# A change to a kernel

A Trainium2 kernel in raw Bass. Each change is traced through the code before it is run; then its result is given, and at the end why.

## The inputs

From the reference program:

~~~python
D_MODEL = 1024
BATCH = 1
SEQ = 512
DEPTH = 2
GRID_W = 64
CTX_LEN = 256
D_FF = 4 * D_MODEL
N_MOD = 6
MLA_HEADS = 8
QK_NOPE = 64
QK_ROPE = 32
QK_DIM = QK_NOPE + QK_ROPE
V_DIM = 64
MLA_WIDTH = MLA_HEADS * V_DIM
Q_LORA = 256
KV_LORA = 128
AXIS_DIM = QK_ROPE // 2
ROPE_THETA = 10000.0
Q_BLOCK = 128
SM_SCALE = 1.0 / math.sqrt(QK_DIM)
CONF_WIDTH = 256
CONF_K = 31
SC_WIDTH = 256
SC_K = 3
MIX_WIDTH = MLA_WIDTH + CONF_WIDTH + SC_WIDTH
Q_END = Q_LORA
KV_START = Q_END
KV_END = KV_START + KV_LORA
ROPE_END = KV_END + QK_ROPE
CONF_END = ROPE_END + 2 * CONF_WIDTH
IN_WIDTH = CONF_END + 3 * SC_WIDTH
EPS = 1e-6
DN_HEADS = 4
DN_DK = 128
DN_DV = 128
DN_CONV = 4
DN_CHUNK = 64
DN_WIDTH = DN_HEADS * DN_DV
POOL_WINDOWS = (2, 4, 8, 16)
POOL_GROUP = 128
POOL_WIDTH = POOL_GROUP * len(POOL_WINDOWS)
SA_HEADS = 4
SA_HEAD_DIM = 128
SA_WIDTH = SA_HEADS * SA_HEAD_DIM
IDX_HEADS = 4
IDX_DIM = 64
TOPK_MAX = 256
NORM_EPS = 1e-6
N_BRANCH = 3
BRANCH_WIDTH = 512
def setup_inputs(seed=0):
    out = dict(first_inputs(seed))
    for name, value in second_inputs(seed + 1).items():
        if name != "x":
            out[name + "_2"] = value
    return out
def setup_inputs(seed=0):
    import zlib
    import numpy as np
    out = dict(_drawn_inputs(seed))
    spreads = {}
    factors = {'g_q': 7.514,
     'conf_dw_b': 5.848,
     'conf_ln_g': 3.876,
     'conf_ln_b': 8.0,
     'norm_g_2': 3.262,
     'gate_b_2': 8.0,
     'dn_onorm_2': 8.0,
     'q_norm_2': 8.0,
     'k_norm_2': 8.0}
    for name, (base, spread) in spreads.items():
        noise = np.random.default_rng([zlib.crc32(name.encode()), seed]).standard_normal(out[name].shape)
        drawn = base * np.exp(spread * noise) if base else spread * noise
        out[name] = jnp.asarray(drawn.astype(out[name].dtype))
    for name, factor in factors.items():
        out[name] = (out[name] * factor).astype(out[name].dtype)
    return out
~~~

## The kernel

This version passes the check below. Parts that the changes do not touch are left out, as marked.

~~~python
import math
from contextlib import ExitStack
import numpy as np
import concourse.bass as bass
from concourse import mybir
L = 2
NH, QD = 8, 96
BIG = 1.0e30
SMALL = -3.0e38
MARK = -3.3e38
SM1 = 1.0 / math.sqrt(96.0)
SM2 = 128.0 ** -0.5
# ... lines 13 to 16 left out
def gate_cols(n, half):
    at = 5452 + 1024 * n + 512 * half
# ... lines 19 to 79 left out
def places(parts):
    at, out = 0, {}
# ... lines 82 to 85 left out
CONSTS = [("ident", 128), ("ut", 128), ("ml", 128), ("mu", 128), ("lev", 7 * 128), ("tri", 128), ("cb", 128),
          ("pc", 64), ("r1c", 4 * 16), ("r1s", 4 * 16), ("rac", 4 * 64), ("ras", 4 * 64),
          ("ric", 4 * 32), ("ris", 4 * 32)]
def constants():
    at, n = places(CONSTS)
    c = np.zeros((128, n), np.float32)
    def put(name, a):
        c[:, at[name][0]:at[name][1]] = np.asarray(a, np.float32).reshape(128, -1)
# ... lines 94 to 105 left out
    put("pc", np.broadcast_to(pc.reshape(1, 64), (128, 64)))
# ... lines 107 to 117 left out
    put("r1c", tiled(np.cos(both)))
    put("r1s", tiled(np.sin(both)))
    for name, dim in (("ra", 128), ("ri", 64)):
        co, si = tables(t, dim)
        put(name + "c", tiled(co))
        put(name + "s", tiled(si))
# ... lines 124 to 137 left out
class Engine:
    def __init__(self, eng, sem, chain, task):
        self.eng, self.sem, self.chain, self.seen, self.task = eng, sem, chain, {}, task
    def wait(self, *toks):
        for t in toks:
            if t is None:
                continue
            if isinstance(t, list):
                self.wait(*t)
                continue
            sem, value = t
            if self.seen.get(sem.name, 0) < value:
                self.seen[sem.name] = value
                self.eng.wait_ge(sem.h, value)
    def __call__(self, make, *waits):
        self.wait(*waits)
        if self.chain:
            self.wait(self.last())
        self.sem.n += 1
        make(self.eng).then_inc(self.sem.h, 1)
        self.task[0].lasts[self.sem.name] = (self.sem, self.sem.n)
        return (self.sem, self.sem.n)
    def quiet(self, make, *waits):
        self.wait(*waits)
        make(self.eng)
    def dma(self, make, sem, *waits):
        self.wait(*waits)
# ... lines 165 to 167 left out
    def last(self):
        return (self.sem, self.sem.n) if self.sem.n else None
class Task:
    def __init__(self, banks, small, st):
        self.gb, self.small, self.st, self.lasts = banks, small, st, {}
class Scope:
    def __init__(self, arena, task):
        self.arena, self.task, self.held = arena, task, []
    def close(self):
        for a, b in self.held:
            self.arena.free(a, b, list(self.task[0].lasts.values()))
        self.held = []
class Arena:
# ... lines 181 to 200 left out
    def free(self, a, b, toks):
        self.holes = sorted(self.holes + [(a, b, toks)], key=lambda h: h[0])
def program(nc, a_wbig, a_wmod, a_x, a_ctx, a_cv, a_cols1, a_cols2, a_rows2, a_const, a_out, stop=None):
# ... lines 204 to 208 left out
    CC, NCC = places(CONSTS)
    units = plan()
    ctx = ExitStack()
    with ctx:
        names = [0]
        arena = Arena((nc.sbuf_base + 31) // 32 * 32, nc.sbuf_top // 32 * 32)
        task = [None]
        def scope():
            return Scope(arena, task)
        whole = scope()
        def sb(shape, dt=f32, stack=None):
# ... lines 220 to 226 stand in the diff
            return Sem(ctx.enter_context(nc.semaphore(name)), name)
        V, A, G, P, S = (Engine(e, sem(n), n in ("s_v", "s_a", "s_g"), task) for e, n in ((nc.vector, "s_v"), (nc.scalar, "s_a"), (nc.gpsimd, "s_g"),
                                                        (nc.tensor, "s_p"), (nc.sync, "s_s")))
        P.eng = Px(P.eng)
        X = sb([128, 4, 1024])
        first = scope()
        XC = sb([128, 2, 1024], stack=first)
        AH, AL = sb([128, 8, 512], f32r), sb([128, 8, 512], f32r)
        NR, NS = 3, 3
        RAW = [sb([128, 1024]) for _ in range(NR)]
        WH = [sb([128, 1024], f32r) for _ in range(NS)]
# ... lines 238 to 246 left out
        half = sb([128, 16])
        def con(name):
            return K[:, CC[name][0]:CC[name][1]]
        def c1(name, i):
            return cols1[:, i, C1[name][0]:C1[name][1]]
# ... lines 252 to 262 left out
        task[0] = main
        def pair():
            sm = task[0].small
            n = next(n for n in sm if n % 2 == 0 and n + 1 in sm and not busy[n] and not busy[n + 1])
# ... lines 267 to 275 left out
        def bank():
            sm = task[0].small
            n = next(n for n in sm if not busy[n])
            sm.remove(n)
            sm.append(n)
            busy[n] = True
            return BK[n], n, list(bfree[n])
        def free_bank(n, *toks):
            busy[n] = False
            bfree[n] = list(toks)
        def run(gen):
            for _ in gen:
                pass
        def both(gen, other, ratio=1.0):
# ... lines 290 to 292 left out
            for _ in gen:
                due += ratio
                while left and due >= 1.0:
                    due -= 1.0
                    task[0] = side
                    left = next(other, "end") != "end"
# ... lines 299 to 301 left out
            if left:
                run(other)
            task[0] = main
            main.small = [4, 5, 6, 7]
            for k_, v_ in side.lasts.items():
                main.lasts[k_] = max(main.lasts.get(k_, v_), v_, key=lambda t: t[1])
# ... lines 308 to 310 left out
        for dst, src in ((SCV[:, :, :], a_cv), (cols1[:, :, :], a_cols1), (K[:, :], a_const)):
            S.dma(lambda e, dst=dst, src=src: e.dma_start(dst, src), s_in1)
        loaded = (s_in1, s_in1.n)
        def load_rest():
            for dst, src in ((XC[:, :, :], a_ctx), (cols2[:, :, :], a_cols2), (rows2[:, :, :], a_rows2),
                             (X[:, :, :], a_x)):
                S.dma(lambda e, dst=dst, src=src: e.dma_start(dst, src), s_in)
            for _ in range(NR):
                fetch()
        offs, at = [], 0
        for u in units:
            offs.append(at)
            at += 128 * u[4] * width(u[5])
# ... lines 324 to 327 left out
        def fetch():
# ... lines 329 to 332 left out
            src = a_wbig[offs[u]:offs[u] + 128 * n].rearrange("(p n) -> p n", p=128)
            dst = RAW[u % NR][:, 0:n]
            parts[u] = S.dma(lambda e: e.dma_start(dst, src), s_raw[u % NR], raw_free[u % NR])
# ... lines 336 to 379 left out
        def gemm(key, mode, act, T, tiles, w, evac, ready):
# ... lines 381 to 384 left out
            for kh in range(tiles // 2):
# ... lines 386 to 392 left out
                for k in range(2):
                    kk = 2 * kh + k
                    P.wait(t1, t2, ready[kk] if isinstance(ready, dict) else ready)
                    for b in range(nb):
                        if kk == 0:
                            P.wait(gfree[task[0].gb[b]])
# ... lines 399 to 422 left out
        def rstd(out, ss, n, inv, eps, *waits):
            t = V(lambda e: e.tensor_scalar(out, ss, inv, eps, ALU.mult, ALU.add), *waits)
            return G(lambda e: e.tensor_tensor(out, out, half[:, 0:n], ALU.pow), t)
        def sumsq(src, junk, out, *waits):
            return A(lambda e: e.activation(junk, src, ACT.Square, accum_out=out), *waits)
        t0 = G(lambda e: e.memset(half[:, :], -0.5))
        for e_ in (V, A, G, P):
            e_.wait(loaded)
        P.wait(t0)
# ... lines 432 to 435 left out
        def fence():
            toks = list(task[0].lasts.values())
            for e_ in (V, A, G, P):
                e_.wait(*toks)
        s_mod = [sem(f"s_mod{n}") for n in range(16)]
        modtok = {}
        def modulation(i, slots, lo, hi):
# ... lines 443 to 445 left out
            free, used = [None] * slots, [None, None]
            got = {}
            bm = c1("b_mod", i)
            def load(j):
                if j < hi:
                    n = j % slots
                    src = a_wmod[(48 * i + j) * 131072:(48 * i + j + 1) * 131072].rearrange("(p n) -> p n", p=128)
                    dst = ring[n][:, :, :].rearrange("p k n -> p (k n)")
                    got[j] = S.dma(lambda e: e.dma_start(dst, src), s_mod[n], free[n])
            def turn(j, a):
                rw = rows[j % 2]
                B, bn, w0 = bank()
                P.wait(a, w0)
# ... lines 459 to 466 left out
            for j in range(lo, hi):
                W, rw = ring[j % slots], rows[j % 2]
                B, bn, w0 = bank()
                P.wait(got[j], scv_ready, w0)
# ... lines 471 to 480 left out
                last = a
# ... lines 482 to 495 left out
        def first_modulation():
# ... lines 497 to 500 left out
            got, free = {}, [None] * 16
            def load(j):
                src = a_wmod[j * 131072:(j + 1) * 131072].rearrange("(p n) -> p n", p=128)
                dst = W[j % 16][:, :, :].rearrange("p k n -> p (k n)")
                got[j] = S.dma(lambda e: e.dma_start(dst, src), s_mod[j % 16], free[j % 16])
# ... lines 506 to 509 left out
            for g in range(6):
                B, bn, w0 = bank()
                P.wait(scv_ready, w0)
                for j in range(4 * g, 4 * g + 4):
                    P.wait(got[j])
# ... lines 515 to 517 left out
                    free[j % 16] = tok
# ... lines 519 to 521 left out
                a = A(lambda e: e.activation(rw[:, :], B[0:2, :], ACT.Copy), tok, used[g % 2])
                free_bank(bn, a)
                B, bn, w0 = bank()
                P.wait(a, w0)
# ... lines 526 to 528 left out
                t = V(lambda e: e.tensor_tensor(MODS[0][:, 4 * g:4 * g + 4, :],
                                                B[:, 0:8].rearrange("p (a b) -> p a b", b=2),
                                                bm[:, 4 * g:4 * g + 4].unsqueeze(2).to_broadcast([128, 4, 2]),
                                                ALU.add), used[g % 2])
                free_bank(bn, t)
                derived(0, 4 * g + 3, t)
            sc.close()
        def store_split(src, k, dst, tmp_free, *waits):
            h, l = dst
            t1 = V(lambda e: e.tensor_copy(h, src), *waits)
            t2 = G(lambda e: e.tensor_tensor(l, src, h.bitcast(f32), ALU.subtract), t1, *waits)
            return [t1, t2]
        def prep(x, nt, scale, shift, stk, afree):
            T = 128 * nt
            A.wait(afree)
            J, jn, w0 = pair()
            tk = None
            for t in range(nt):
                tk = sumsq(x[:, t, :], J[:, :], task[0].st[:, t:t + 1], w0 if t == 0 else None)
            free_pair(jn, [tk])
            r = task[0].st[:, 8:8 + nt]
            tr = rstd(r, task[0].st[:, 0:nt], nt, 1.0 / 1024, 1e-6, tk)
# ... lines 551 to 554 left out
            for k in range(8):
                y, f = xn[k % 2], tm[k % 2]
                a = V(lambda e: e.tensor_tensor(y[:, :, :], x[:, :, 128 * k:128 * k + 128],
                                                r.unsqueeze(2).to_broadcast([128, nt, 128]), ALU.mult),
                      tr, xfree[k % 2])
                B, bn, w0 = bank()
                P.wait(a, w0)
# ... lines 562 to 569 left out
                if shift is None:
                    e1 = A(lambda e: e.activation(f[:, :], B[:, 0:T], ACT.Copy, scale=scale(k)), tok, tfree[k % 2])
                else:
                    e1 = A(lambda e: e.activation(f[:, :], B[:, 0:T], ACT.Identity, bias=shift(k),
                                                  scale=scale(k)), tok, tfree[k % 2])
                free_bank(bn, e1)
                ready[k] = store_split(f[:, :], k, (AH[:, k, 0:T], AL[:, k, 0:T]), None, e1, afree)
                tfree[k % 2] = ready[k]
            return ready
        def row_of(col, stk, *waits):
            row = sb([128, 1024], stack=stk)
            Q, qn, w0 = pair()
            P.wait(w0, *waits)
            P.wait(modtok[0], modtok.get(1))
            for j in range(8):
                tok = P(lambda e: e.matmul(Q[:, 128 * j:128 * j + 128],
                                           col[:, j:j + 1].to_broadcast([128, 128]), ident, start=True, stop=True))
            t = A(lambda e: e.activation(row[:, :], Q[:, :], ACT.Copy), tok)
            free_pair(qn, [t])
            return row, t
        def residual(x, y, nt, row, trow, stk, ready):
            J, jn, w0 = pair()
            for t in range(nt):
                tk = sumsq(y[:, t, :], J[:, :], task[0].st[:, t:t + 1], w0 if t == 0 else None, ready)
            free_pair(jn, [tk])
            r = task[0].st[:, 8:8 + nt]
            tr = rstd(r, task[0].st[:, 0:nt], nt, 1.0 / 1024, 1e-6, tk)
            for t in range(nt):
                a = V(lambda e: e.scalar_tensor_tensor(y[:, t, :], y[:, t, :], r[:, t:t + 1], row[:, :],
                                                       ALU.mult, ALU.mult), tr, trow)
                V(lambda e: e.tensor_tensor(x[:, t, :], x[:, t, :], y[:, t, :], ALU.add), a)
        def rotate(dst, p1, p2, co, si, tmp, waits):
            d1, d2 = dst
            ta, tb, tc, td = tmp
            a = V(lambda e: e.tensor_tensor(ta, p1, co, ALU.mult), *waits)
            b = V(lambda e: e.tensor_tensor(tb, p2, si, ALU.mult))
            c = G(lambda e: e.tensor_tensor(tc, p2, co, ALU.mult), *waits)
            d = G(lambda e: e.tensor_tensor(td, p1, si, ALU.mult))
            u = V(lambda e: e.tensor_tensor(d1, ta, tb, ALU.subtract), a, b, c, d)
            return [u, V(lambda e: e.tensor_tensor(d2, tc, td, ALU.add), c, d)]
        def transposes(out, srcs, waits):
            P.wait(*waits)
            for j, (o, s_) in enumerate(zip(out, srcs)):
                f = (lambda e, o=o, s_=s_: e.transpose(o, s_, ident))
                if j < len(srcs) - 1:
# ... lines 615 to 624 stand in the diff
            nh = (nk + 1) // 2 * 128
            was = task[0].small
            task[0].small = list(range(8))
            kq = {}
            def load_head(h, last):
                b = h % 2
                Q, qn, w0 = pair()
                tok = transposes([Q[0:96, 128 * t:128 * t + 128] for t in range(nt)],
                                 [qtm[:, t, 96 * h:96 * h + 96] for t in range(nt)], [w0])
                eq = A(lambda e: e.activation(QT[b][:, :], Q[0:96, 0:128 * nt], ACT.Copy), tok, free_h[b])
                got, at = [eq], eq
                for k0 in range(0, nk, 4):
                    kn = min(4, nk - k0)
                    base = 512 if k0 == 0 else 0
                    tok = transposes([Q[0:64, base + 128 * j:base + 128 * j + 128] for j in range(kn)],
                                     [ktm[:, k0 + j, 64 * h:64 * h + 64] for j in range(kn)],
                                     [at if k0 else None])
                    at = V(lambda e: e.tensor_copy(KT[b][0:64, 128 * k0:128 * (k0 + kn)],
                                                   Q[0:64, base:base + 128 * kn]), tok, free_h[b], eq)
                    got.append(at)
                if h < 2:
                    for k0 in range(0, nk, 4):
                        kn = min(4, nk - k0)
                        tok = transposes([Q[0:96, 128 * j:128 * j + 128] for j in range(kn)],
                                         [ktm[:, k0 + j, 448:544] for j in range(kn)], [at, eq])
                        at = V(lambda e: e.tensor_copy(KT[b][64:96, 128 * k0:128 * (k0 + kn)],
                                                       Q[64:96, 0:128 * kn]), tok)
                        got.append(at)
                free_pair(qn, [at, eq])
# ... lines 654 to 660 stand in the diff
                    c0, cn = j * nh, min(nh, nk * 128 - j * nh)
                    tok = P(lambda e: e.matmul(Q[:, 512 * j:512 * j + cn], QT[b][:, 128 * t:128 * t + 128],
                                               KT[b][:, c0:c0 + cn], start=True, stop=True))
                free_h[b] = [tok]
                lg = Q.rearrange("p (a n) -> p a n", a=2)[:, :, 0:nh]
# ... lines 666 to 681 stand in the diff
                    ev.append(V(lambda e: e.tensor_copy(PT[m][:, 512:128 * nk], Q[:, 512:128 * nk]), tok, free_t[m]))
                return Q, qn, ev, ri, tn
            def valued(u, job):
                Q, qn, ev, ri, tn = job
                h, t = divmod(u, nt)
                m = u % 2
                P.wait(ev)
                for j in range(nk):
                    tok = P(lambda e: e.matmul(Q[:, 896:960], PT[m][:, 128 * j:128 * j + 128],
                                               Vb[:, j, 64 * h:64 * h + 64], start=(j == 0), stop=(j == nk - 1)))
                free_t[m] = tok
                o = V(lambda e: e.tensor_scalar(Z8[:, t, 64 * h:64 * h + 64], Q[:, 896:960], ri, None, ALU.mult),
# ... lines 694 to 699 stand in the diff
            for u in range(n_u + 2):
# ... lines 701 to 711 stand in the diff
            T = 128 * nt
            t_off = 0 if s else 2
            rope = not s
            sub = scope()
            ready = prep(x, nt, lambda k: SA1S[i][:, 0, k, s:s + 1], lambda k: MODS[i][:, k, s:s + 1], sub, modtok[i])
            z = Z8[:, 0:416 * nt].rearrange("p (t n) -> p t n", t=nt)
            zt = []
            def ev_z(b, B, tok):
                t = A(lambda e: e.activation(z[:, b, 0:416], B[:, 0:416], ACT.Copy), tok)
# ... lines 721 to 730 stand in the diff
            rr = task[0].st[:, 8:16]
            if nt < 4:
                V(lambda e: e.memset(rr, 1.0))
            a = rstd(rr[:, 0:nt], task[0].st[:, 0:nt], nt, 1.0 / 256, 1e-6, tk, V.last())
            b = rstd(rr[:, 4:4 + nt], task[0].st[:, 4:4 + nt], nt, 1.0 / 128, 1e-6, tk, V.last())
            for t in range(nt):
                a1 = V(lambda e: e.tensor_scalar(z[:, t, 0:256], z[:, t, 0:256], rr[:, t:t + 1], None, ALU.mult), a, b)
                a2 = V(lambda e: e.tensor_scalar(z[:, t, 256:384], z[:, t, 256:384], rr[:, 4 + t:5 + t], None,
                                                 ALU.mult), b)
            gq, gkv = c1("g_q", i), c1("g_kv", i)
            zr = []
            for j in range(3):
                if last_ctx and j < 2:
                    continue
                B, bn, w0 = bank()
# ... lines 746 to 748 left out
                zr.append(A(lambda e: e.activation(zT[:, j, 0:T], B[:, 0:T], ACT.Copy, scale=sc), tok))
                free_bank(bn, zr[-1])
            kr = z[:, 0:nt, 384:416]
            if rope:
                kv = kr.rearrange("p t (h a c) -> p t h a c", h=2, a=2)
                tmp = [sb([128, nt, 2, 8], stack=sub) for _ in range(4)]
                co = con("r1c").rearrange("p (t h c) -> p t h c", t=4, h=2)
                si = con("r1s").rearrange("p (t h c) -> p t h c", t=4, h=2)
                krt = rotate((kv[:, :, :, 0, :], kv[:, :, :, 1, :]), kv[:, :, :, 0, :], kv[:, :, :, 1, :], co, si,
                             [x_[:, :, :, :] for x_ in tmp], [zt])
            else:
                krt = zt
            if not last_ctx:
# ... lines 762 to 771 stand in the diff
                    G(lambda e: e.memset(U[:, c, 0:15], 0.0))
                    tz = G(lambda e: e.memset(U[:, c, T + 15:T + 30], 0.0))
                hold = {}
                def ev_cf(b, B, tok):
                    if b < 2:
                        hold[b] = A(lambda e: e.activation(U[:, b, 15:15 + T], B[:, 0:T], ACT.Copy), tok)
                        return [hold[b]]
                    c = b - 2
                    t = A(lambda e: e.activation(gg[:, c, :], B[:, 0:T], ACT.Tanh, scale=0.5), tok)
                    t1 = V(lambda e: e.tensor_scalar(gg[:, c, :], gg[:, c, :], 0.5, 0.5, ALU.mult, ALU.add), t)
# ... lines 782 to 784 left out
                yield from gemm("cf", "FM", (AH, AL), T, 8, 512, ev_cf, ready)
                W = c1("conf_dw_w", i).rearrange("p (c k) -> p c k", c=2)
                db = c1("conf_dw_b", i)
                for c in range(2):
                    t = V(lambda e: e.tensor_scalar(Cv[:, c, :], U[:, c, 0:T], W[:, c, 0:1], db[:, c:c + 1],
                                                    ALU.mult, ALU.add), hold[2 + c], tz)
                    for k in range(1, 31):
                        t = V(lambda e, k=k: e.scalar_tensor_tensor(Cv[:, c, :], U[:, c, k:k + T], W[:, c, k:k + 1],
                                                                    Cv[:, c, :], ALU.mult, ALU.add), t)
                conv_done = t
                for c in range(2):
                    G(lambda e: e.memset(H2[:, c, 0:1], 0.0))
                    tz = G(lambda e: e.memset(H2[:, c, T + 1:T + 2], 0.0))
                hs = {}
                def ev_sc(b, B, tok):
                    if b < 2:
                        hs[b] = A(lambda e: e.activation(H2[:, b, 1:1 + T], B[:, 0:T], ACT.Copy), tok)
# ... lines 802 to 804 left out
                    W3 = c1("sc_dw_w", i).rearrange("p (c k) -> p c k", c=2)
                    c = b - 2
                    t = V(lambda e: e.tensor_scalar(S2[:, c, :], H2[:, c, 0:T], W3[:, c, 0:1], None, ALU.mult),
                          hs[b], tz)
                    for k in range(1, 3):
                        t = V(lambda e, k=k: e.scalar_tensor_tensor(S2[:, c, :], H2[:, c, k:k + T], W3[:, c, k:k + 1],
                                                                    S2[:, c, :], ALU.mult, ALU.add), t)
                    hs[b] = t
                    return [hs[b]]
                yield from gemm("sc", "FM", (AH, AL), T, 8, 512, ev_sc, ready)
                def ev_sb(b, B, tok):
                    hs[b] = V(lambda e: e.tensor_tensor(S2[:, b, :], B[:, 0:T], S2[:, b, :], ALU.mult), tok, hs[b + 2])
                    return [hs[b]]
                adone = yield from gemm("sb", "FM", (AH, AL), T, 8, 256, ev_sb, ready)
            co = con("r1c").rearrange("p (t h c) -> p t h c", t=4, h=2)
            si = con("r1s").rearrange("p (t h c) -> p t h c", t=4, h=2)
            if not last_ctx:
                us = [use("wq"), use("wq")]
                Wq = [RAW[u % NR][:, 0:768].rearrange("p (k n) -> p k n", k=2) for u in us]
                for t in range(nt):
                    Q, qn, w0 = pair()
                    P.wait(parts[us[0]], parts[us[1]], w0, zr)
# ... lines 827 to 830 left out
                    ev = A(lambda e: e.activation(qtm[:, t, :].rearrange("p (a n) -> p a n", a=2),
                                                  Q[:, :].rearrange("p (a n) -> p a n", a=2)[:, :, 0:384], ACT.Copy), tok)
                    free_pair(qn, [ev])
                    if rope:
                        v = qtm[:, t, :].rearrange("p (h n) -> p h n", h=8)[:, :, 64:96]
                        v = v.rearrange("p h (b a c) -> p h b a c", b=2, a=2)
                        rotate((v[:, :, :, 0, :], v[:, :, :, 1, :]), v[:, :, :, 0, :], v[:, :, :, 1, :],
                               co[:, t, :, :].unsqueeze(1).to_broadcast([128, 8, 2, 8]),
                               si[:, t, :, :].unsqueeze(1).to_broadcast([128, 8, 2, 8]),
                               [x_[:, :, :, :] for x_ in rt], [ev, V.last(), G.last()])
                for u in us:
                    release_raw(u, tok)
            V(lambda e: e.tensor_copy(ktm[:, t_off:t_off + nt, 512:544], kr), krt)
            u = use("wkv")
            for t in range(nt):
                Q, qn, w0 = pair()
                P.wait(parts[u], w0, zr)
                for hf in range(2):
                    tok = P(lambda e: e.matmul(Q[:, 512 * hf:512 * hf + 512], zT[:, 2, 128 * t:128 * t + 128],
                                               RAW[u % NR][:, 512 * hf:512 * hf + 512], start=True, stop=True))
                q3 = Q[:, :].rearrange("p (h n) -> p h n", h=8)
                k3 = ktm[:, t_off + t, 0:512].rearrange("p (h n) -> p h n", h=8)
                e1 = A(lambda e: e.activation(k3, q3[:, :, 0:64], ACT.Copy), tok)
                e2 = V(lambda e: e.tensor_copy(Vb[:, t_off + t, :].rearrange("p (h n) -> p h n", h=8),
                                               q3[:, :, 64:128]), tok, e1)
# ... lines 856 to 930 stand in the diff
                def ev(b, B, tok):
                    if b % 2:
                        t = A(lambda e: e.activation(y[:, b, 512 * hf:512 * hf + 512], B[:, :], ACT.Copy), tok)
                    else:
                        t = V(lambda e: e.tensor_copy(y[:, b, 512 * hf:512 * hf + 512], B[:, :]), tok)
                    yt.append(t)
                    return [t]
                yield from gemm(key, "TM", act or (AH, AL), 128 * nt, 8, 512, ev, ready)
            return yt
        def mlp(i, s, x, nt):
            T = 128 * nt
            stk = scope()
# ... lines 943 to 949 left out
            for g in range(4):
                done = {}
                for hf in range(2):
                    def ev(b, B, tok, hf=hf):
# ... lines 954 to 957 left out
                        done[kk] = store_split(q[:, :], kk, (BH[:, kk, :], BL[:, kk, :]), None, c, bfree)
                        rfree[kk % 3] = done[kk]
                        return [a]
                    yield from gemm("w1", "FM", (AH, AL), T, 8, 512, ev, ready)
                for hf in range(2):
                    def ev(b, B, tok, hf=hf, g=g):
# ... lines 964 to 966 left out
                        else:
                            ytok[(b, hf)] = V(lambda e: e.tensor_tensor(y, B[:, :], y, ALU.add), tok, ytok[(b, hf)])
# ... lines 969 to 971 left out
                    bfree = yield from gemm("w2", "TM", (BH, BL), T, 8, 512, ev, done)
            residual(x, Y, nt, row, trow, stk, list(ytok.values()))
            stk.close()
        LN = [sb([128, 2, 256], stack=first) for _ in range(L)]
        def ln_rows():
            for i in range(L):
                B, bn, w0 = bank()
                P.wait(w0)
                for j, name in enumerate(("conf_ln_g", "conf_ln_b")):
                    for c in range(2):
                        col = c1(name, i)[:, c:c + 1].to_broadcast([128, 128])
                        tok = P(lambda e: e.matmul(B[:, 256 * j + 128 * c:256 * j + 128 * c + 128], col, ident,
                                                   start=True, stop=True))
                t = A(lambda e: e.activation(LN[i][:, :, :].rearrange("p a b -> p (a b)"), B[:, :], ACT.Copy), tok)
                free_bank(bn, t)
        def block1():
            first_mod = first_modulation()
            next(first_mod)
            load_rest()
            run(first_mod)
            for e_ in (V, A, G):
                e_.wait((s_in, s_in.n))
            ln_rows()
            for i in range(L):
                stk = scope()
                ktm = sb([128, 6, 544], stack=stk)
                Vb = sb([128, 6, 512], stack=stk)
                own = scope()
                Z8 = sb([128, 1024], stack=own)
                qtm = sb([128, 2, 768], stack=own)
                zsc = scope()
                zT = sb([128, 3, 256], stack=zsc)
                if i == 0:
                    ready = yield from mix1(i, 1, XC, 2, Z8, qtm, ktm, Vb, zT, zsc, False)
                    sub = scope()
# ... lines 1007 to 1010 left out
                    sub.close()
                else:
                    yield from mix1(i, 1, XC, 2, Z8, qtm, ktm, Vb, zT, zsc, True)
                zsc.close()
                own.close()
                if i == 0:
                    start_fill(modulation(0, 4, 24, 48), 0.5)
                own = scope()
                Z8 = sb([128, 2048], stack=own)
                qtm = sb([128, 4, 768], stack=own)
                zsc = scope()
                zT = sb([128, 3, 512], stack=zsc)
                ready = yield from mix1(i, 0, X, 4, Z8, qtm, ktm, Vb, zT, zsc, False)
                own.close()
                stk.close()
                stk = scope()
# ... lines 1027 to 1030 left out
                stk.close()
# ... lines 1032 to 1041 left out
        def silu_psum(dst, B, tok, *waits):
            a = A(lambda e: e.activation(dst, B, ACT.Tanh, scale=0.5), tok, *waits)
# ... lines 1044 to 1046 left out
        def gates(i, n, hf, GT, gt, ready, gfree_):
            bt = hgb[i][:, :]
            def ev_g(b, B, tok):
                c = A(lambda e: e.activation(GT[:, b, :], B, ACT.Tanh, scale=0.5,
                                             bias=bt[:, 8 * n + 4 * hf + b:8 * n + 4 * hf + b + 1]), tok,
# ... lines 1052 to 1067 left out
        def delta_in(i, F, ready):
            sub = scope()
            U = sb([128, 4, 515], stack=sub)
# ... lines 1071 to 1096 left out
        def delta(i, F, SM, SZ, za):
# ... lines 1098 to 1117 left out
            B, bn, w0 = bank()
# ... lines 1119 to 1128 left out
            def mm4(o, lhs, rhs, *waits):
                P.wait(*waits)
# ... lines 1131 to 1135 left out
            def turn4(o, src, *waits):
                return transposes([o[:, 128 * h:128 * h + 128] for h in range(4)], [src[:, h, :] for h in range(4)],
                                  list(waits))
            def rstd_g(out, ss, inv, *waits):
                t = G(lambda e: e.tensor_scalar(out, ss, inv, 1e-6, ALU.mult, ALU.add), *waits)
# ... lines 1141 to 1145 left out
            def chunk(n, D, s_):
# ... lines 1147 to 1168 left out
                P.wait(w0)
# ... lines 1170 to 1263 left out
                P.wait(w0, tqg, tv, tAT)
# ... lines 1265 to 1288 left out
            def lane(ns):
                D = [h4(sb([128, 512], stack=stk)[:, :]) for _ in range(7)]
                s_ = sb([128, 36], stack=stk)
# ... lines 1292 to 1298 left out
        def pooling(i, SZ, ready):
# ... lines 1300 to 1307 left out
            def ev(b, B, tok):
                U = U2[0]
                a = A(lambda e: e.activation(U[:, 16:528], B[:, :], ACT.Copy), tok, pooled.get(b - 1))
                src, w, t = U[:, :], 1, [a, tz]
                bufs = [W1, W2]
                for m in range(b + 1):
# ... lines 1314 to 1316 left out
                    src, w = dst[:, :], 2 * w
# ... lines 1318 to 1332 left out
            for b in range(4):
                B, bn, w0 = bank()
# ... lines 1335 to 1342 left out
        def sparse_in(i, SM, SZ, KT, QT, VV, IQ, IK, wi, ready, ya):
            sub = scope()
            TMs = [sb([128, 4, 512], stack=sub) for _ in range(2)]
            rt = [sb([128, 5, 64], stack=sub) for _ in range(4)]
# ... lines 1347 to 1371 left out
            def turn_heads(key, TM, dst):
                for h in range(4):
                    B, bn, w0 = bank()
# ... lines 1375 to 1398 left out
            for h in range(5):
                B, bn, w0 = bank()
# ... lines 1401 to 1406 left out
        def sparse(i, SZ, KT, QT, VV, IQ, IK, wi, out):
# ... lines 1408 to 1413 left out
            PP, PT = sb([128, 2, 512], stack=stk), sb([128, 2, 512], stack=stk)
# ... lines 1415 to 1417 left out
            def select(t):
                nk, sc, bias = 128 * (t + 1), scs[0], biases[t % 2]
# ... lines 1420 to 1423 left out
                for h in range(4):
                    B, bn, w0 = bank()
# ... lines 1426 to 1445 left out
            free = {"p": None, "t": None, "o": None}
            def attend(t):
                nk, bias = 128 * (t + 1), biases[t % 2]
                cs = slice(128 * t, 128 * t + 128)
                for hp in range(2):
                    bs = []
                    for j in range(2):
                        B, bn, w0 = bank()
# ... lines 1454 to 1456 left out
                    mx, nm, rs, ri = (sm[:, 16 + 2 * j:18 + 2 * j] for j in range(4))
# ... lines 1458 to 1463 left out
                    for j in range(2):
                        te = A(lambda e: e.activation(PP[:, j, 0:nk], PP[:, j, 0:nk], ACT.Exp, bias=nm[:, j:j + 1],
                                                      scale=SM2, accum_out=rs[:, j:j + 1]), a)
                    yield
                    tr = V(lambda e: e.reciprocal(ri, rs), te)
                    for j in range(2):
                        B, bn, w0 = bank()
                        tk = transposes([B[:, 128 * k:128 * k + 128] for k in range(t + 1)],
                                        [PP[:, j, 128 * k:128 * k + 128] for k in range(t + 1)], [w0, te])
                        e_ = A(lambda e: e.activation(PT[:, j, 0:nk], B[:, 0:nk], ACT.Copy), tk, free["t"])
# ... lines 1474 to 1476 left out
                    B, bn, w0 = bank()
                    P.wait(w0, e_)
# ... lines 1479 to 1490 left out
                B, bn, w0 = bank()
# ... lines 1492 to 1508 left out
        def to_branch(SZ, Y, waits):
            return {c: store_split(SZ[:, c, :], c, (Y[0][:, c, :], Y[1][:, c, :]), None, waits) for c in range(4)}
        def block2():
            first.close()
            for i in range(L):
                hgb.append(sb([128, 24]))
                t = V(lambda e: e.tensor_scalar(hgb[i][:, :], c2("gate_b_2", i), 0.5, None, ALU.mult))
                A.wait(t)
            for i in range(L):
# ... lines 1518 to 1533 left out
                def pool_part():
# ... lines 1535 to 1538 left out
                    sub, zsc = scope(), scope()
# ... lines 1540 to 1557 left out
                KT, QT, VV = (sb([128, 4, 512], stack=asc) for _ in range(3))
# ... lines 1559 to 1597 left out
        else:
            load_rest()
            for e_ in (V, A, G):
                e_.wait((s_in, s_in.n))
# ... lines 1602 to 1605 left out
        if stop is None or stop[0] in "bl":
# ... lines 1607 to 1609 left out
        S.wait(V.last(), A.last(), G.last(), P.last())
        t = S.dma(lambda e: e.dma_start(a_out.rearrange("b (t p) d -> p (b t) d", p=128), X[:, :, :]), s_out)
        S.wait(t)
        for p in s_raw:
            if p.n:
                S.wait((p, p.n))
# ... lines 1616 to 1618 left out
        _, name, index, row, tiles, cols = u
# ... lines 1620 to 1657 left out
~~~

## The check

Each version is built for the chip and then run in the instruction-level simulator with its race detector on. The run must end, and the outputs must be finite and agree with the reference within bounds. A version can fail by a data race, a semaphore race, a deadlock, NaN or inf, wrong values, a read of memory that it has not written, or a refusal by the build. The simulator fills memory that was never written with NaN and refuses most reads of bytes that still belong to an earlier tile.

## Change 1, to the kernel above

~~~diff
--- before.py
+++ after.py
@@ -220,7 +220,7 @@
             names[0] += 1
             a, b, toks = arena.take(4 * int(np.prod(shape[1:])))
             (stack or whole).held.append((a, b))
-            for e_ in (V, A, G, P, S):
+            for e_ in (V, A, G, S):
                 e_.wait(*toks)
             return nc.alloc_sbuf_tensor_at(f"t{names[0]}", shape, dt, offset=a)
         def sem(name):
@@ -615,10 +615,10 @@
                     P.quiet(f)
                 else:
                     return P(f)
-        def attention1(qtm, ktm, Vb, nk, nt, Z8, stk):
+        def attention1(qtm, ktm, Vb, nk, nt, Z8, stk, finish, aside):
             KT = [sb([96, nk * 128], stack=stk) for _ in range(2)]
             QT = [sb([96, nt * 128], stack=stk) for _ in range(2)]
-            PP = [sb([128, nk * 128], stack=stk) for _ in range(3)]
+            PP = [sb([128, nk * 128], stack=stk) for _ in range(2)]
             PT = [sb([128, nk * 128], stack=stk) for _ in range(2)]
             sm = task[0].st
             free_h, free_p, free_t, free_s = [[], []], [None] * 3, [None] * 2, [None] * 3
@@ -654,7 +654,7 @@
                 kq[h] = got
             def logits(u):
                 h, t = divmod(u, nt)
-                b, n = h % 2, u % 3
+                b, n, m = h % 2, u % 3, u % 2
                 Q, qn, w0 = pair()
                 P.wait(w0, kq[h])
                 for j in range(2):
@@ -666,16 +666,16 @@
                 mx, nm, rs, ri = (sm[:, 32 + 4 * n + j:33 + 4 * n + j] for j in range(4))
                 a = V(lambda e: e.tensor_reduce(mx, lg, AX.XY, ALU.max), tok, free_s[n])
                 a = G(lambda e: e.tensor_scalar(nm, mx, -SM1, None, ALU.mult), a)
-                te = A(lambda e: e.activation(PP[n][:, :].rearrange("p (a n) -> p a n", a=2), lg, ACT.Exp,
-                                              bias=nm, scale=SM1, accum_out=rs), a, free_p[n])
+                te = A(lambda e: e.activation(PP[m][:, :].rearrange("p (a n) -> p a n", a=2), lg, ACT.Exp,
+                                              bias=nm, scale=SM1, accum_out=rs), a, free_p[m])
                 return Q, qn, te, rs, ri
             def turned(u, job):
                 Q, qn, te, rs, ri = job
                 n, m = u % 3, u % 2
                 tn = V(lambda e: e.reciprocal(ri, rs), te)
                 tok = transposes([Q[:, 128 * j:128 * j + 128] for j in range(nk)],
-                                 [PP[n][:, 128 * j:128 * j + 128] for j in range(nk)], [te])
-                free_p[n] = tok
+                                 [PP[m][:, 128 * j:128 * j + 128] for j in range(nk)], [te])
+                free_p[m] = tok
                 c = min(512, 128 * nk)
                 ev = [A(lambda e: e.activation(PT[m][:, 0:c], Q[:, 0:c], ACT.Copy), tok, free_t[m])]
                 if nk > 4:
@@ -694,6 +694,7 @@
                       tok, tn)
                 free_s[u % 3] = o
                 free_pair(qn, [o] + ev)
+                return o
             load_head(0, None)
             jobs, turn_ = {}, {}
             n_u = NH * nt
@@ -701,11 +702,14 @@
                 if u < n_u:
                     jobs[u] = logits(u)
                 if u >= 2:
-                    valued(u - 2, turn_.pop(u - 2))
+                    o = valued(u - 2, turn_.pop(u - 2))
+                    if u - 2 >= n_u - nt:
+                        finish(u - 2 - n_u + nt, o)
                 if 1 <= u <= n_u:
                     turn_[u - 1] = turned(u - 1, jobs.pop(u - 1))
                 if u % nt == (1 if nt > 1 else 0) and u // nt + 1 < NH:
                     load_head(u // nt + 1, None)
+                next(aside, None)
                 yield
             task[0].small = was
         def mix1(i, s, x, nt, Z8, qtm, ktm, Vb, zT, zsc, last_ctx):
@@ -721,10 +725,10 @@
                 zt.append(t)
                 return [t]
             yield from gemm("zt", "TM", (AH, AL), T, 8, 416, ev_z, ready)
-            fence()
             sub.close()
             sub = scope()
-            J = sb([128, 256], stack=sub)
+            sub2 = scope()
+            J = sb([128, 256], stack=sub2)
             for t in range(nt):
                 sumsq(z[:, t, 0:256], J[:, :], task[0].st[:, t:t + 1], A.last())
                 tk = sumsq(z[:, t, 256:384], J[:, 0:128], task[0].st[:, 4 + t:5 + t], A.last())
@@ -762,10 +766,10 @@
                 Cv = sb([128, 2, T], stack=sub)
                 S2 = sb([128, 2, T], stack=sub)
                 gg = S2
-                m1 = sb([128, 256], stack=sub)
+                m1 = sb([128, 512], stack=sub)
                 m2 = sb([128, 256], stack=sub)
-                rt = [sb([128, 8, 2, 8], stack=sub) for _ in range(4)]
-                sub2 = scope()
+                cst = sb([128, nt, 16], stack=sub)
+                rt = [sb([128, 8, 2, 8], stack=sub2) for _ in range(4)]
                 U = sb([128, 2, T + 30], stack=sub2)
                 H2 = sb([128, 2, T + 2], stack=sub2)
                 for c in range(2):
@@ -856,75 +860,79 @@
                 free_pair(qn, [e1, e2])
             release_raw(u, tok)
             if last_ctx:
-                fence()
+                sub2.close()
                 sub.close()
                 return
-            g_br = c1("g_branch", i)
-            lg_, lb_ = c1("conf_ln_g", i), c1("conf_ln_b", i)
-            G_ln = LN[i]
-            fence()
+            g_br, G_ln = c1("g_branch", i), LN[i]
             sub2.close()
-            mf = sb([128, 4, T], stack=sub)
-            for t in range(nt):
+            zsc.close()
+            tcv = [V.last(), adone]
+            done = {0: [], 4: []}
+            def put(src, c0, t, *waits):
                 B, bn, w0 = bank()
-                tok = transposes([B[:, 128 * c:128 * c + 128] for c in range(2)] +
-                                 [B[:, 256 + 128 * c:384 + 128 * c] for c in range(2)],
-                                 [Cv[:, c, 128 * t:128 * t + 128] for c in range(2)] +
-                                 [S2[:, c, 128 * t:128 * t + 128] for c in range(2)], [w0, V.last()])
-                s_ = task[0].st[:, 16:32]
-                a = V(lambda e: e.bn_stats(s_[:, 0:6], B[:, 0:256]), tok)
-                a = V(lambda e: e.bn_aggr(s_[:, 6:8], s_[:, 0:6]), a)
-                b = rstd(s_[:, 8:9], s_[:, 7:8], 1, 1.0, 1e-6, a)
-                a = V(lambda e: e.tensor_scalar(m1[:, :], B[:, 0:256], s_[:, 6:7], s_[:, 8:9], ALU.subtract, ALU.mult),
-                      b, P.last())
-                a = V(lambda e: e.tensor_tensor(m1[:, :], m1[:, :], G_ln[:, 0, :], ALU.mult), a)
-                a = V(lambda e: e.tensor_tensor(m1[:, :], m1[:, :], G_ln[:, 1, :], ALU.add), a)
-                c = A(lambda e: e.activation(m2[:, :], m1[:, :], ACT.Tanh, scale=0.5), a)
-                a = V(lambda e: e.tensor_scalar(m2[:, :], m2[:, :], 0.5, 0.5, ALU.mult, ALU.add), c)
-                a = V(lambda e: e.tensor_tensor(m1[:, :], m1[:, :], m2[:, :], ALU.mult), a)
-                c = sumsq(m1[:, :], J[:, :], s_[:, 9:10], a)
-                c = sumsq(B[:, 256:512], J[:, :], s_[:, 10:11], c)
-                d = rstd(s_[:, 11:13], s_[:, 9:11], 2, 1.0 / 256, 1e-6, c)
-                a = V(lambda e: e.tensor_scalar(m1[:, :], m1[:, :], s_[:, 11:12], None, ALU.mult), d)
-                b = V(lambda e: e.tensor_scalar(m2[:, :], B[:, 256:512], s_[:, 12:13], None, ALU.mult), d)
-                free_bank(bn, b)
-                B2, bn2, w0 = bank()
-                tok = transposes([B2[:, 128 * c:128 * c + 128] for c in range(4)],
-                                 [m1[:, 0:128], m1[:, 128:256], m2[:, 0:128], m2[:, 128:256]], [a, b, w0])
-                a = V(lambda e: e.tensor_tensor(mf[:, :, 128 * t:128 * t + 128],
-                                                B2[:, :].rearrange("p (c n) -> p c n", c=4),
-                                                g_br[:, 4:8].unsqueeze(2).to_broadcast([128, 4, 128]), ALU.mult), tok)
-                free_bank(bn2, a)
-            for c in range(4):
-                store_split(mf[:, c, :], c, (AH[:, 4 + c, 0:T], AL[:, 4 + c, 0:T]), None, a, adone)
-            fence()
+                tok = transposes([B[:, 128 * c:128 * c + 128] for c in range(4)],
+                                 [src[:, 128 * c:128 * c + 128] for c in range(4)], [w0, *waits])
+                v = src.rearrange("p (c n) -> p c n", c=4)
+                h, l = (x_[:, c0:c0 + 4, 128 * t:128 * t + 128] for x_ in (AH, AL))
+                a = V(lambda e: e.tensor_tensor(v, B.rearrange("p (c n) -> p c n", c=4),
+                                                g_br[:, c0:c0 + 4].unsqueeze(2).to_broadcast([128, 4, 128]),
+                                                ALU.mult), tok)
+                free_bank(bn, a)
+                a = V(lambda e: e.tensor_copy(h, v), a, adone)
+                b = G(lambda e: e.tensor_tensor(l, v, h.bitcast(f32), ALU.subtract), a, adone)
+                done[c0] += [a, b]
+                return [a, b]
+            def conv_tail():
+                free = []
+                for t in range(nt):
+                    ts, s_ = slice(128 * t, 128 * t + 128), cst[:, t, :]
+                    B, bn, w0 = bank()
+                    tok = transposes([B[:, 128 * c:128 * c + 128] for c in range(4)],
+                                     [Cv[:, 0, ts], Cv[:, 1, ts], S2[:, 0, ts], S2[:, 1, ts]], [w0, tcv])
+                    a = A(lambda e: e.activation(m1[:, :], B, ACT.Copy), tok, free)
+                    free_bank(bn, a)
+                    yield
+                    u, v = m1[:, 0:256], m1[:, 256:512]
+                    a = V(lambda e: e.bn_stats(s_[:, 0:6], u), a)
+                    a = V(lambda e: e.bn_aggr(s_[:, 6:8], s_[:, 0:6]), a)
+                    a = G(lambda e: e.tensor_scalar(s_[:, 8:9], s_[:, 7:8], 1e-6, None, ALU.add), a)
+                    b = G(lambda e: e.tensor_tensor(s_[:, 8:9], s_[:, 8:9], half[:, 0:1], ALU.pow), a)
+                    yield
+                    a = G(lambda e: e.tensor_scalar(u, u, s_[:, 6:7], s_[:, 8:9], ALU.subtract, ALU.mult), b)
+                    a = G(lambda e: e.tensor_tensor(u, u, G_ln[:, 0, :], ALU.mult), a)
+                    a = G(lambda e: e.tensor_tensor(u, u, G_ln[:, 1, :], ALU.add), a)
+                    yield
+                    c = A(lambda e: e.activation(m2[:, :], u, ACT.Tanh, scale=0.5), a)
+                    a = G(lambda e: e.tensor_scalar(m2[:, :], m2[:, :], 0.5, 0.5, ALU.mult, ALU.add), c)
+                    a = G(lambda e: e.tensor_tensor(u, u, m2[:, :], ALU.mult), a)
+                    yield
+                    c = sumsq(u, m2[:, :], s_[:, 9:10], a)
+                    c = sumsq(v, m2[:, :], s_[:, 10:11], c)
+                    a = G(lambda e: e.tensor_scalar(s_[:, 11:13], s_[:, 9:11], 1.0 / 256, 1e-6, ALU.mult, ALU.add), c)
+                    d = G(lambda e: e.tensor_tensor(s_[:, 11:13], s_[:, 11:13], half[:, 0:2], ALU.pow), a)
+                    a = G(lambda e: e.tensor_scalar(u, u, s_[:, 11:12], None, ALU.mult), d)
+                    a = G(lambda e: e.tensor_scalar(v, v, s_[:, 12:13], None, ALU.mult), d)
+                    yield
+                    free = put(m1[:, :], 4, t, a)
+                    yield
+            def finish(t, o):
+                src = at[:, t, :]
+                B, bn, w0 = bank()
+                ss, rr_ = cst[:, t, 13:14], cst[:, t, 14:15]
+                a = sumsq(src, B, ss, o, w0)
+                free_bank(bn, a)
+                a = G(lambda e: e.tensor_scalar(rr_, ss, 1.0 / 512, 1e-6, ALU.mult, ALU.add), a)
+                a = G(lambda e: e.tensor_tensor(rr_, rr_, half[:, 0:1], ALU.pow), a)
+                a = V(lambda e: e.tensor_scalar(src, src, rr_, None, ALU.mult), a)
+                put(src, 0, t, a)
+            asub = scope()
+            at = Z8[:, 0:512 * nt].rearrange("p (t n) -> p t n", t=nt)
+            tail = conv_tail()
+            yield from attention1(qtm, ktm, Vb, 2 if s else 6, nt, at, asub, finish, tail)
+            run(tail)
+            asub.close()
             sub.close()
-            zsc.close()
-            sub = scope()
-            at = Z8[:, 0:512 * nt].rearrange("p (t n) -> p t n", t=nt)
-            yield from attention1(qtm, ktm, Vb, 2 if s else 6, nt, at, sub)
-            fence()
-            sub.close()
-            sub = scope()
-            J = sb([128, 512], stack=sub)
-            mf = [sb([128, T], stack=sub) for _ in range(2)]
-            for t in range(nt):
-                tk = sumsq(at[:, t, :], J[:, :], task[0].st[:, t:t + 1], A.last())
-            tr = rstd(task[0].st[:, 8:8 + nt], task[0].st[:, 0:nt], nt, 1.0 / 512, 1e-6, tk)
-            for t in range(nt):
-                a = V(lambda e: e.tensor_scalar(at[:, t, :], at[:, t, :], task[0].st[:, 8 + t:9 + t], None, ALU.mult), tr)
-            ready = {k: [V.last(), G.last()] for k in range(4, 8)}
-            for c in range(4):
-                B, bn, w0 = bank()
-                tok = transposes([B[:, 128 * t:128 * t + 128] for t in range(nt)],
-                                 [at[:, t, 128 * c:128 * c + 128] for t in range(nt)], [a, w0])
-                b = A(lambda e: e.activation(mf[c % 2][:, :], B[:, 0:T], ACT.Copy, scale=g_br[:, c:c + 1]), tok,
-                      ready.get(c - 2))
-                free_bank(bn, b)
-                ready[c] = store_split(mf[c % 2][:, :], c, (AH[:, c, 0:T], AL[:, c, 0:T]), None, b)
-            fence()
-            sub.close()
-            return ready
+            return {k: done[k // 4 * 4] for k in range(8)}
         def project(key, nt, y, ready, act=None):
             yt = []
             for hf in range(2):
~~~

### Trace

1. The hunks in order:
 - `sb`: P is dropped from the engines that wait on the tokens of a reused SBUF range.
 - `attention1`: gains `finish` and `aside`; `PP` goes from 3 buffers to 2.
 - `logits`/`turned`: `PP` and `free_p` are indexed by `m = u % 2`; `st` statistics and `free_s` stay on `n = u % 3`.
 - `valued`: returns `o`; the loop calls `finish` for the last head and steps `aside`.
 - `mix1` start: one `fence()` removed; `J` and `rt` move into an early `sub2`; `m1` grows to 512 columns; `cst` is new.
 - `mix1` tail: four more fences go on the full path and one on `last_ctx`. The convolution tail becomes a generator inside attention, `zsc` closes early, `put` fills AH/AL in place of `mf`, and `finish` normalises attention rows.

2. `sb` without P. P writes only PSUM, so a reused SBUF range needs no P wait for P's own writes. Earlier P reads are in `task[0].lasts`, and V, A, G and S wait on those before overwriting. Freed ranges therefore stay safe. The old wait also advanced P past A and V, however, so any P read without its own producer wait may have leaned on it. This is carried to step 6.

3. `PP` with two buffers. u=0 writes PP[0], u=1 writes PP[1]. At loop step 1, `turned(0)` sets `free_p[0]`. At u=2, `logits(2)` waits on `free_p[0]` before A overwrites PP[0]. A middle trip u=17 uses PP[1] after `turned(15)`, which ran at step 16. The last, u=31 for nt=4, uses PP[1] after `turned(29)`. The list `free_p` has at least two entries. Closed by `a, free_p[m]`.

4. Banks inside attention. At `logits(u)`, jobs u-1 and u-2 hold two pairs and the new one makes three, so six of eight banks are busy. `valued(u-2)` frees a pair before `finish` takes a bank. `load_head` can make it three pairs again, then frees its own. `conv_tail` calls `free_bank(bn, a)` before its first yield, and `put` frees before returning. No single bank is held over a yield, so a pair remains for the next `logits`. Closed by those calls.

5. New operands. G touches `m1`, `m2`, `cst`, `half`, `LN`, `at`, AH and AL, all SBUF. `finish` lets A write squares into bank `B` at 512 fp32, one bank, which the Trainium skill's PSUM page permits for ScalarE. In `cst`, columns 0 to 12 belong to the convolution and 13, 14 to `finish`, so they do not collide. `m1` is reused only after `free`, which is the `[a, b]` of `put`; `b` on G reads it last. AH/AL columns are written after `adone`. Each column is written before `done` is returned, because attention calls `finish` for every `t` of the last head and `run(tail)` exhausts the tail.

6. Does P still wait for what the first `load_head` reads? The fence that stood before attention waited P, among others, on all last tokens. Take the first context pass: i=0, s=1, nt=2, `t_off` 0, no rope, nk=2. The relevant P waits are:
 - wq t=0 and t=1: `P.wait(parts[us[0]], parts[us[1]], w0, zr)`.
 - wkv t=0 and t=1: `P.wait(parts[u], w0, zr)`.
 The last producers are `e1 = A(... activation(k3, ...))`, writing `ktm[:, 0, 0:512]` and `ktm[:, 1, 0:512]`. The tokens go to `free_pair(qn, [e1, e2])`, and P waits on that list when that pair is taken again.

7. Nothing after wkv t=1 takes its pair again before attention. The code runs `release_raw`, `sub2.close()`, `zsc.close()` and `tcv = [...]`, then creates the generator `tail`, which has not started. `attention1` allocates KT, QT, PP and PT through `sb`, which now waits on V, A, G and S only. It then sets `task[0].small = list(range(8))` and calls `load_head(0, None)`. The shown search takes the first free even pair of that list, banks 0 and 1, not the pair just released by wkv.

8. In `load_head(0)` the qtm transposes wait on `[w0]`, the old free tokens of that pair. With two rotating pairs in the small set, wkv t=0 and t=1 would already have waited on the A tokens of wq t=0 and t=1, so qtm may be covered. The K transposes follow: sources `ktm[:, 0, 0:64]` and `ktm[:, 1, 0:64]`, waits `[at if k0 else None]`. With k0=0 that is `[None]`, hence no wait. The chain on A does not help, because P never waits on `eq` before this read. `at` is used as a wait only for k0=4, which does not exist at nk=2.

9. Could `w0` of banks 0 and 1 carry `e1` of wkv t=1? Even if gemm's release bookkeeping, which is left out, feeds the same tokens, those come from gemm evacuations issued before `e1`. The body of the pair chooser is partly left out, but the printed choice starts at bank 0. Could rotation details save it? Whether or not the pair list rotates, the `e1` of t=1 is the newest A token and no later P wait names it. P queue order says nothing about A having finished its copy. So P's transpose of `ktm[:, 1, 0:64]` is unordered against A's write of the same bytes: a data race.

10. The image pass, nt=4, t_off=2. wkv t=2 and t=3 would reuse the two pairs and wait on the `e1`, `e2` of t=0 and t=1, covering ktm blocks 2 and 3. Blocks 4 and 5 are transposed at k0=4 after V's `at`, which follows `e2` of t=3, which waited on `e1`. That pass closes for ktm by the accident of pair reuse; the context pass has only two tiles and does not.

11. A second exposure is PSUM banks 0 and 1. `ev_sb` evacuates gemm banks with V, and attention then takes 0 and 1. P waits on `gfree` within gemm, while `bank` and `pair` use `bfree`. Whether the two are joined is left out, so this is only a possible second race of the same class.

12. Space. Attention now holds Cv 4096, S2 4096, m1 2048, m2 1024 and cst 256 bytes per partition beside KT 6144, QT 4096, PP 6144 and PT 6144. It saves 3072 on PP. The resident total cannot be formed from the printed lines, so a build refusal is possible but not shown.

13. Weighing: the stale-order read in step 9 is present by construction in the first context attention, before any output exists. A space refusal would come earlier but is only a possibility. No cycle of waits was found, and values could be right by luck of timing, but the race detector would meet the unordered ktm read. The forecast is a data race between A's `e1` copy and P's first K transposes, after both the fence and P's wait in `sb` were removed.

Verdict before the run: it fails with a data race (chance of passing: 14 in 100).

### Result

The version failed with a data race.

~~~text
RaceCondition: Single-core race (core 0)
READ(t48_474) without proper synchronization with prior op WRITE(t48_474) which is Activation instruction #53, but this READ is only synchronized with Activation instructions through #52.
Prior Instruction I-1445 : ACT Activation wait:S[s_a]>=52 out=[dt.float32@t48_474_set:[[3264, 128], [1, 512]]] in=[dt.float32@ps_set+2048:[[4096, 128], [128, 8], [1, 64]], 0, 1, 0] func=ActivationFunctionType.Copy  update:S[s_a]++1
Current Instruction I-1487 :  PE Matmult out=[dt.float32@ps_set+512:[[4096, 64], [1, 128]]] in=[dt.float32@t14_62_set:[[2624, 128], [1, 128]], dt.float32@t48_474_set:[[3264, 128], [1, 64]]] start_tensor_calc=True stop_tensor_calc=True is_transpose=True tile_size=(128, 64) tile_position=(0, 0) 
~~~

## Trying a fix

Steps 6 to 9 found this fault. Activation instruction #53 (I-1445) fits wkv's last `e1`, writing `t48_474`, which is `ktm`; PE's I-1487 is the first K transpose, ordered only through #52. One wait for P before `load_head(0, None)` also covers `qtm` and, likely, step 11's banks.

~~~diff
--- before.py
+++ after.py
@@ -696,4 +696,5 @@
                 free_pair(qn, [o] + ev)
                 return o
+            P.wait(A.last(), V.last(), G.last())
             load_head(0, None)
             jobs, turn_ = {}, {}
~~~

A's last token is at or after the last `e1`, and V's last token is at or after V's own ktm and qtm writes, so every ktm and qtm write now precedes P's transposes, and earlier evacuations precede P's first use of banks 0 to 7. All three tokens are issued before the wait, so no cycle arises, and no tile is added. The simulator was reached, so space and bank choice passed the build. What remains is another P read, in left-out lines, that leaned on a removed fence or on `sb`. Chance of passing: 77 in 100.

The patched version passed the check.

The run confirms the wait in `load_head`'s path, though not on a chip. It cures the fault. The cause misnames the write: activation #53 starts at ktm offset 0, so it is the `e1` of t=0, not "wkv's last `e1`". The three-engine wait restores part of the ordering that the change took from P and orders more than K needs; its use for `qtm` and the banks, guessed partly from left-out lines, was not tested alone.

## Why change 1 failed

P must wait on the producer of what it reads, directly or through another engine's waits: its queue order says nothing of A. The original's fences before attention made P wait for every last token, and `sb` added P waits; the change drops both. The Trainium skill's overview says engines synchronise only through semaphores and calls unsynced access a real hazard, so a chip could transpose stale keys.

The trace in hindsight. The forecast was right. Steps 6 to 8 decided it. Step 9 singled out `ktm[:, 1, 0:64]`; the reported pair is block 0, which steps 6 and 8 also covered. The block 1 race is likely but not reported.

Step 8 is false in "`at` is used as a wait only for k0=4": the `h < 2` transposes of `ktm[:, k0 + j, 448:544]` wait on `[at, eq]`, though only after the racing read.

The run confirms banks 0 and 1 and closes step 12's space doubt. Steps 7 to 11 leaned in part on left-out bank code, and the runs do not test step 10's image pass without the added wait. Step 11's second exposure stays unproven in the failing version; the added V and A waits order it in the patched version.

To carry over. When a fence or an allocator's wait for one engine is removed, take that engine's reads and writes that leaned on it and find, for each earlier access they conflict with, a wait that covers it, directly or through another engine's waits, especially where a pass has too few tiles to reuse its PSUM pairs.
